# A change to a kernel

A Trainium2 kernel in Tile. Each change is traced through the code before it is run; then its result is given, and at the end why.

## The inputs

From the reference program:

~~~python
D_MODEL = 1024
BATCH = 1
SEQ = 1024
DEPTH = 1
GDN_HEADS = 4
GDN_DK = 128
GDN_DV = 128
CONV_WIDTH = 4
GLA_HEADS = 4
GLA_DK = 128
GLA_DV = 256
GLA_GATE_RANK = 16
GLA_TAU = 16.0
CHUNK = 64
D_FF = 4 * D_MODEL
EPS = 1e-6
GDN_QK = GDN_HEADS * GDN_DK
GDN_V = GDN_HEADS * GDN_DV
GLA_QK = GLA_HEADS * GLA_DK
GLA_V = GLA_HEADS * GLA_DV
IN_SPLITS = (GDN_QK, GDN_QK, GDN_V, GDN_V, GDN_HEADS, GDN_HEADS,
             GLA_QK, GLA_QK, GLA_V, GLA_V, GLA_GATE_RANK,
             D_MODEL, D_MODEL)
IN_COLS = sum(IN_SPLITS)
kernel_name = 'hybrid_gdn_gla_sqrelu_sandwich'
_drawn_inputs = setup_inputs
def setup_inputs(seed: int = 0) -> dict:
    key = jax.random.key(seed)
    ks = jax.random.split(key, 20)
    f32 = jnp.float32
    L, D = DEPTH, D_MODEL
    def normal(k, shape, scale):
        return jax.random.normal(k, shape, f32) * scale
    def gain(k, shape):
        return 1.0 + 0.02 * jax.random.normal(k, shape, f32)
    x = jax.random.normal(ks[0], (BATCH, SEQ, D), f32)
    w_in = normal(ks[1], (L, D, IN_COLS), D ** -0.5)
    conv_w = normal(ks[2], (L, CONV_WIDTH, 2 * GDN_QK + GDN_V), CONV_WIDTH ** -0.5)
    a_log = jnp.log(jax.random.uniform(ks[3], (L, GDN_HEADS), f32, 1.0, 16.0))
    dt = jnp.exp(jax.random.uniform(ks[4], (L, GDN_HEADS), f32, np.log(1e-3), np.log(1e-1)))
    dt_bias = dt + jnp.log(-jnp.expm1(-dt))
    gdn_norm = gain(ks[5], (L, GDN_DV))
    gla_gate_w2 = normal(ks[6], (L, GLA_GATE_RANK, GLA_QK), GLA_GATE_RANK ** -0.5)
    gla_gate_b = normal(ks[7], (L, GLA_QK), 0.01)
    gla_norm = gain(ks[8], (L, GLA_DV))
    w_out_a = normal(ks[9], (L, GDN_V, D), GDN_V ** -0.5)
    w_out_b = normal(ks[10], (L, GLA_V, D), GLA_V ** -0.5)
    w_o = normal(ks[11], (L, D, D), D ** -0.5)
    norm_mix_pre = gain(ks[12], (L, D))
    norm_mix_post = gain(ks[13], (L, D))
    norm_mlp_pre = gain(ks[14], (L, D))
    norm_mlp_post = gain(ks[15], (L, D))
    w_mlp_up = normal(ks[16], (L, D, D_FF), D ** -0.5)
    w_mlp_down = normal(ks[17], (L, D_FF, D), D_FF ** -0.5)
    return {'x': x, 'w_in': w_in, 'conv_w': conv_w, 'a_log': a_log, 'dt_bias': dt_bias,
            'gdn_norm': gdn_norm, 'gla_gate_w2': gla_gate_w2, 'gla_gate_b': gla_gate_b,
            'gla_norm': gla_norm, 'w_out_a': w_out_a, 'w_out_b': w_out_b, 'w_o': w_o,
            'norm_mix_pre': norm_mix_pre, 'norm_mix_post': norm_mix_post,
            'norm_mlp_pre': norm_mlp_pre, 'norm_mlp_post': norm_mlp_post,
            'w_mlp_up': w_mlp_up, 'w_mlp_down': w_mlp_down}
def setup_inputs(seed=0):
    import zlib
    import numpy as np
    out = dict(_drawn_inputs(seed))
    spreads = {}
    factors = {'gdn_norm': 17.31,
     'gla_gate_b': 8.0,
     'gla_norm': 20.397,
     'norm_mix_post': 3.685,
     'norm_mlp_pre': 13.608,
     'norm_mlp_post': 17.882}
    for name, (base, spread) in spreads.items():
        noise = np.random.default_rng([zlib.crc32(name.encode()), seed]).standard_normal(out[name].shape)
        drawn = base * np.exp(spread * noise) if base else spread * noise
        out[name] = __import__('jax').numpy.asarray(drawn.astype(out[name].dtype))
    for name, factor in factors.items():
        out[name] = (out[name] * factor).astype(out[name].dtype)
    return out
~~~

## The kernel

This version passes the check below. Parts that the changes do not touch are left out, as marked.

~~~python
from contextlib import ExitStack
import concourse.bass as bass
import concourse.tile as tile
from concourse import mybir
from concourse._compat import with_exitstack
F32 = mybir.dt.float32
F32R = mybir.dt.float32r
U32 = mybir.dt.uint32
AF = mybir.ActivationFunctionType
ALU = mybir.AluOpType
AX = mybir.AxisListType
PSUM = bass.MemoryType.PSUM
DRAM = bass.MemoryType.DRAM
P = 128
S = 1024
D = 1024
KT = D // P
NTOK = S // P
H = 4
EPS = 1e-6
TAU = 16.0
DFF = 4096
HP = 2000
HPX = 600
HPE = 2000
GTAIL = "7"
GORDER = "k0 v0 r0 k1 v1 r1 k2 v2 r2 k3 v3 r3 g6"
HPM = 1500
LAT = 1.6
CONV = 8.0
NORM = 5.0
INV = 45.0
GPRE = 4.0
ORDER = "v0 d0 q1 z0 g0 v2 g1 q2 g2 q3 z2 g3 g4 g5"
C_AQ, C_AK, C_AV, C_AZ, C_AB, C_AA = 0, 512, 1024, 1536, 2048, 2052
C_BQ, C_BK, C_BV, C_BR, C_GLR = 2056, 2568, 3080, 4104, 5128
C_GA, C_GB = 5144, 6168
class TensorClock:
    def __init__(self, eng):
        self.eng, self.t = eng, 0.0
    def matmul(self, out, lhsT, rhs, start, stop):
        n = 1
        for d in rhs.shape[1:]:
            n *= d
        self.t += n * (1 if rhs.dtype == F32R else 4) / 2400.0
        return self.eng.matmul(out, lhsT, rhs, start=start, stop=stop)
    def transpose(self, out, in_, identity):
        self.t += in_.shape[-1] * 2 / 2400.0
        return self.eng.transpose(out=out, in_=in_, identity=identity)
def drive(T, main, lanes):
# ... lines 51 to 54 left out
    def mark(name):
        ev[name] = T.t
        print('EV',name,round(T.t,1))
    def start_time(pre):
        return max([ev[e] + d for e, d in pre], default=T.t) if all(e in ev for e, _ in pre) else None
    def step(job):
        try:
            job[1] = T.t, next(job[2])
            job[1] = T.t + (job[1][1] or 0.0)
            return True
        except StopIteration:
            mark(job[0])
            return False
    big = None
    while main or big or any(lanes.values()) or cur:
        moved, later = False, []
        for ln, todo in lanes.items():
# ... lines 72 to 76 left out
            if ln in cur:
                if cur[ln][1] <= T.t:
                    if not step(cur[ln]):
                        del cur[ln]
                    moved = True
                    break
                later.append(cur[ln][1])
        if moved:
            continue
        if big is None and main:
# ... lines 87 to 90 left out
            elif t0 is not None:
                later.append(t0)
        if big:
            if not step(big):
# ... lines 95 to 105 left out
):
    nc = tc.nc
    V, A, G, T, SP = nc.vector, nc.scalar, nc.gpsimd, TensorClock(nc.tensor), nc.sync
# ... lines 109 to 111 left out
    const = ctx.enter_context(tc.tile_pool(name="const", bufs=1))
    dram = ctx.enter_context(tc.tile_pool(name="dram", bufs=1, space=DRAM))
    wraw = ctx.enter_context(tc.tile_pool(name="wraw", bufs=4))
    wsp = ctx.enter_context(tc.tile_pool(name="wsp", bufs=3))
    psg = ctx.enter_context(tc.tile_pool(name="psg", bufs=4, space=PSUM))
    psm = ctx.enter_context(tc.tile_pool(name="psm", bufs=1, space=PSUM))
    def gbank():
        return psg.tile([P, 512], F32, tag="g", name="g")
    mturn = [0]
    def mbank(tag=None):
        if tag is None:
            tag = "tlro"[mturn[0] % 4]
            mturn[0] += 1
        return psm.tile([P, 512], F32, tag=tag, name="m" + tag)
    def tt(out, a, b, op, eng=None):
        (eng or V).tensor_tensor(out=out, in0=a, in1=b, op=op)
    def ts(out, a, s1, op0, s2=None, op1=None, eng=None):
        if op1 is None:
            (eng or V).tensor_scalar(out=out, in0=a, scalar1=s1, scalar2=None, op0=op0)
        else:
            (eng or V).tensor_scalar(out=out, in0=a, scalar1=s1, scalar2=s2, op0=op0, op1=op1)
    def stt(out, a, s, b, op0, op1, eng=None):
        (eng or V).scalar_tensor_tensor(out=out, in0=a, scalar=s, in1=b, op0=op0, op1=op1)
    def act(out, a, func, **kw):
        A.activation(out=out, in_=a, func=func, **kw)
    def bc(ap, n):
        return ap.unsqueeze(2).broadcast_to([ap.shape[0], ap.shape[1], n])
    def rsqrt(out, a, scale, bias):
        ts(out, a, scale, ALU.mult, bias, ALU.add, eng=G)
        G.tensor_tensor(out=out, in0=out, in1=mhalf[:, 0:1].broadcast_to(list(out.shape)), op=ALU.pow)
    ones = const.tile([P, P], F32, name="ones")
    G.memset(ones, 1.0)
    mhalf = const.tile([P, 2], F32, name="mhalf")
    for i, e in enumerate((-0.5, 0.5)):
        G.memset(mhalf[:, i:i + 1], e)
    ident = const.tile([P, P], F32, name="ident")
    G.affine_select(out=ident, in_=ones, pattern=[[-1, P]], compare_op=ALU.is_equal, fill=0.0,
                    base=0, channel_multiplier=1)
    upper = const.tile([P, P], F32, name="upper")
    G.affine_select(out=upper, in_=ones, pattern=[[1, P]], compare_op=ALU.is_ge, fill=0.0,
                    base=0, channel_multiplier=-1)
    def row_bc(src, n, name, pool=None):
        t = (pool or const).tile([P, n], F32, name=name)
        SP.dma_start(out=t, in_=src.unsqueeze(0).broadcast_to([P, n]) if len(src.shape) == 1
                     else src.broadcast_to([P, n]))
        return t
    d_oa = dram.tile([H, P, S], F32, name="d_oa")
    d_ob = dram.tile([8, P, S], F32, name="d_ob")
    d_sig = dram.tile([16, P, S], F32, name="d_sig")
    d_x1 = dram.tile([S, D], F32, name="d_x1")
    d_g = dram.tile([H * NTOK, P], F32, name="d_g")
    d_inv = dram.tile([H, NTOK, 4, 32, 32], F32, name="d_inv")
    d_z = dram.tile([H, NTOK, 4, 32, 32], F32, name="d_z")
    def split(raw, shape, pool, tag, bufs=None, eng=None):
        hi = pool.tile(shape, F32R, tag=tag + "h", name=tag + "h", bufs=bufs)
        lo = pool.tile(shape, F32R, tag=tag + "l", name=tag + "l", bufs=bufs)
        with tc.high_priority(offset=HP):
            A.copy(out=hi, in_=raw)
            tt(lo, raw, hi.bitcast(F32), ALU.subtract, eng=eng)
        return hi, lo
    def load_slab(parts, eng=None):
        raw = wraw.tile([P, 2, 256], F32, tag="w", name="w")
        c = 0
        for ap in parts:
            n = ap.shape[2]
            SP.dma_start(out=raw[:, :, c:c + n], in_=ap)
            c += n
        return split(raw, [P, 2, 256], wsp, "w", eng=eng)
    def mm3(ps, lh, ll, rh, rl, first, last):
        T.matmul(ps, lh, rh, start=first, stop=False)
        T.matmul(ps, lh, rl, start=False, stop=False)
        T.matmul(ps, ll, rh, start=False, stop=last)
    def run(gen):
        while True:
            try:
                next(gen)
            except StopIteration as e:
                return e.value
    def gemm_fm(*a, **kw):
        return run(gemm_fm_(*a, **kw))
    def gemm_fm_(slabs, nkt, rhs_hi, rhs_lo, lead=0, load=None, banks=None, pre=()):
        banks = banks or [[gbank() for _ in range(2)] for _ in range(2)]
        wt = dict(enumerate(pre))
        for qt in range(4 if pre else 0):
            ts_, cs_ = slice(qt * 256, qt * 256 + 256), slice(qt % 2 * 256, qt % 2 * 256 + 256)
            for s, (hi, lo) in wt.items():
                for b in range(2):
                    cs = slice(b * P, b * P + P)
                    for k in range(2):
                        kt = 2 * s + k
                        mm3(banks[b][qt // 2][:, cs_], hi[:, k, cs], lo[:, k, cs], rhs_hi[:, kt, ts_], rhs_lo[:, kt, ts_],
                            kt == 0 and qt % 2 == 0, False)
        steps = [(s, (0,)) for s in range(lead)] + [(s, (1,)) for s in range(lead)]
        steps += [(s, (0, 1)) for s in range(lead + len(pre), nkt // 2)]
        for s, us_ in steps:
            if s not in wt:
                wt[s] = (load or load_slab)(slabs(s))
            hi, lo = wt[s]
            for b in range(2):
                for u in us_:
                    for k in range(2):
                        kt = 2 * s + k
                        us = slice(u * 512, u * 512 + 512)
                        cs = slice(b * P, b * P + P)
                        mm3(banks[b][u], hi[:, k, cs], lo[:, k, cs], rhs_hi[:, kt, us], rhs_lo[:, kt, us],
                            kt == 0, kt == nkt - 1)
                        yield
        return banks
# ... lines 220 to 232 left out
    def win_slab(*cols):
        w = 256 // len(cols)
        return lambda s: [win[:, 2 * s:2 * s + 2, c:c + w] for c in cols]
    hp = tc.alloc_tile_pool(name="hp", bufs=1, side="right", reuse_waits="tile")
    hT = hp.tile([P, KT, S], F32R, name="hT")
    hL = hp.tile([P, KT, S], F32R, name="hL")
    sgp = tc.alloc_tile_pool(name="sgp", bufs=2, reuse_waits="tile")
    gp = tc.alloc_tile_pool(name="gp", bufs=1, reuse_waits="tile")
    sm = gp.tile([112, S], F32, name="sm")
    bt = gp.tile([P, NTOK, 8], F32, name="bt")
    grow = gp.tile([32, P], F32, name="grow")
    def g3(name):
        return gp.tile([P, H, NTOK], F32, name=name)
    beta, neg, yv, u_, s_, s2, pl, gr, gc, eg, ef, egl = (g3(n) for n in (
        "beta", "neg", "yv", "u_", "s_", "s2", "pl", "gr", "gc", "eg", "ef", "egl"))
    with tc.tile_pool(name="xp", bufs=3) as xp:
        pre = []
        for t in range(NTOK):
            xt = xp.tile([P, D], F32, tag="xt", name="xt", bufs=NTOK)
            SP.dma_start(out=xt, in_=x2[t * P:(t + 1) * P, :])
            if t == 0:
                wpre = row_bc(norm_mix_pre[0], D, "wpre", xp)
            elif t < 4:
                pre.append(load_slab(win_slab(C_AK, C_AQ)(t - 1), G))
            xn = xp.tile([P, D], F32, tag="xn", name="xn", bufs=2)
            rs = xp.tile([P, 1], F32, tag="rs", name="rs")
            act(xn, xt, AF.Square, accum_out=rs)
            rsqrt(rs, rs, 1.0 / D, EPS)
            stt(xn, xt, rs, wpre, ALU.mult, ALU.mult)
            for g in range(2):
                pt = mbank()
                for k in range(4):
                    T.transpose(out=pt[:, k * P:(k + 1) * P], in_=xn[:, (g * 4 + k) * P:(g * 4 + k + 1) * P],
                                identity=ident)
                pv = pt.rearrange("p (k c) -> p k c", c=P)
                dst = (slice(None), slice(g * 4, g * 4 + 4), slice(t * P, t * P + P))
                A.copy(out=hT[dst], in_=pv)
                tt(hL[dst], pv, hT[dst].bitcast(F32), ALU.subtract)
        vecs = wraw.tile([P, 2, 256], F32, tag="w", name="w")[:, 0, 0:P]
        V.memset(vecs, 0.0)
        SP.dma_start(out=vecs[0:48, :], in_=conv_w[0].rearrange("j (b c) -> (j b) c", c=P))
        SP.dma_start(out=vecs[48:52, :], in_=gla_gate_b[0].rearrange("(b c) -> b c", c=P))
        SP.dma_start(out=vecs[52:53, :], in_=gdn_norm[0:1, :])
        SP.dma_start(out=vecs[53:55, :], in_=gla_norm[0].rearrange("(b c) -> b c", c=P))
        chan = const.tile([P, 55], F32, name="chan")
        vp = mbank()
        T.transpose(out=vp[:, 0:P], in_=vecs, identity=ident)
        V.tensor_copy(out=chan[:, 0:52], in_=vp[:, 0:52])
        ts(chan[:, 52:55], vp[:, 52:55], 0.5, ALU.mult)
        dtb = row_bc(dt_bias[0], H, "dtb")
        nea = row_bc(a_log[0], H, "nea")
        act(nea, nea, AF.Exp)
        ts(nea, nea, -1.0, ALU.mult)
    def decays(cv):
        ws = cv.tile([P, KT, 24], F32, name="ws", tag="Xc")
        SP.dma_start(out=ws[:, :, 0:8], in_=win[:, :, C_AB:C_AB + 8])
        SP.dma_start(out=ws[:, :, 8:24], in_=win[:, :, C_GLR:C_GLR + 16])
        wx = cv.tile([P, KT, P], F32R, name="wx", tag="Ai", bufs=1)
        with tc.high_priority(offset=HP):
            V.memset(wx.bitcast(F32), 0.0)
            for c, r, n in ((0, 0, 8), (8, 32, 16)):
                wv = ws[:, :, c:c + n]
                A.copy(out=wx[:, :, r:r + n], in_=wv)
                tt(wx[:, :, r + 64:r + 64 + n], wv, wx[:, :, r:r + n].bitcast(F32), ALU.subtract)
        for u in range(2):
            us = slice(u * 512, u * 512 + 512)
            ps = gbank()
            for kt in range(KT):
                T.matmul(ps, wx[:, kt, :], hT[:, kt, us], start=kt == 0, stop=False)
                T.matmul(ps, wx[:, kt, :], hL[:, kt, us], start=False, stop=kt == KT - 1)
                yield
            A.copy(out=sm[:, us], in_=ps[0:112, :])
    def decays2():
        for g in range(2):
            yield LAT
            pb = mbank("tl"[g])[:, 0:288].rearrange("p (t c) -> p t c", c=72)
            for t in range(4):
                T.transpose(out=pb[:, t, :], in_=sm[0:72, (g * 4 + t) * P:(g * 4 + t + 1) * P], identity=ident[0:72, 0:72])
            V.tensor_copy(out=bt[:, g * 4:g * 4 + 4, :], in_=pb[:, :, 0:8])
            tt(bt[:, g * 4:g * 4 + 4, :], pb[:, :, 64:72], bt[:, g * 4:g * 4 + 4, :], ALU.add)
        btb = bt[:, :, 0:4].rearrange("p t h -> p h t")
        bta = bt[:, :, 4:8].rearrange("p t h -> p h t")
        act(beta, btb, AF.Tanh, scale=0.5)
        ts(beta, beta, 0.5, ALU.mult, 0.5, ALU.add)
        tt(yv, bta, bc(dtb, NTOK), ALU.add)
        act(u_, yv, AF.Abs)
        act(u_, u_, AF.Exp, scale=-1.0)
        ts(s_, u_, 2.0, ALU.add)
        V.reciprocal(out=s_, in_=s_)
        tt(s_, s_, u_, ALU.mult)
        tt(s2, s_, s_, ALU.mult)
        ts(pl, s2, 2.0 / 17, ALU.mult, 2.0 / 15, ALU.add)
        for c in (13, 11, 9, 7, 5, 3, 1):
            tt(pl, pl, s2, ALU.mult)
            ts(pl, pl, 2.0 / c, ALU.add)
        tt(pl, pl, s_, ALU.mult)
        ts(yv, yv, 0.0, ALU.max)
        tt(gr, yv, pl, ALU.add)
        tt(gr, gr, bc(nea, NTOK), ALU.mult)
        grf = gr.rearrange("p h t -> p (h t)")
        yield 10.0
        pg = mbank("t")
        T.matmul(pg[:, 0:32], upper, grf, start=True, stop=True)
        T.matmul(pg[:, 32:64], ones, grf, start=True, stop=True)
        gcf = gc.rearrange("p h t -> p (h t)")
        V.tensor_copy(out=gcf, in_=pg[:, 0:32])
        act(eg, gc, AF.Exp)
        ts(neg, eg, -1.0, ALU.mult)
        tt(ef, pg[:, 32:64].rearrange("p (h t) -> p h t", t=NTOK), gc, ALU.subtract)
        ts(ef, ef, 0.0, ALU.min)
        act(ef, ef, AF.Exp)
        act(egl, pg[:, 32:64].rearrange("p (h t) -> p h t", t=NTOK), AF.Exp)
        yield LAT
        pgt = mbank("l")
        T.transpose(out=pgt[0:32, 0:P], in_=gcf, identity=ident)
        V.tensor_copy(out=grow, in_=pgt[0:32, 0:P])
        SP.dma_start(out=d_g, in_=grow)
    def conv_block(banks, blk, cv, tag):
        xc = cv.tile([P, 3 + S], F32, tag="xc", name="xc", bufs=2)
        G.memset(xc[:, 0:3], 0.0)
        y = cv.tile([P, S], F32, tag=tag, name=tag, bufs=2)
        def wc(j):
            return chan[:, j * 12 + blk:j * 12 + blk + 1]
        with tc.high_priority(offset=HP):
          for u in range(2):
            A.copy(out=xc[:, 3 + u * 512:3 + u * 512 + 512], in_=banks[u])
            act(y[:, u * 512:u * 512 + 512], banks[u], AF.Copy, scale=wc(3))
        for j in (2, 1, 0):
            stt(y, xc[:, j:j + S], wc(j), y, ALU.mult, ALU.add)
        act(xc[:, 3:3 + S], y, AF.Tanh, scale=0.5)
        stt(y, xc[:, 3:3 + S], 1.0, y, ALU.add, ALU.mult)
        return y
    def t4(ps):
        return ps.rearrange("p (t c) -> p t c", c=P)
    def transpose4(src, u):
        ps = mbank("t")
        for i in range(4):
            c = (u * 4 + i) * P
            T.transpose(out=ps[:, i * P:(i + 1) * P], in_=src[:, c:c + P], identity=ident)
        return t4(ps)
    def gdn_pre(h, qy, ky, vy, cv, mark):
        def sm8(tag):
            return cv.tile([P, NTOK], F32, tag=tag, name=tag, bufs=2)
        def b4(tag, bufs):
            return cv.tile([P, 4, P], F32, tag=tag, name=tag, bufs=bufs)
        ssk, ssq, cw, ncw, irk = (sm8(n) for n in ("ssk", "ssq", "cw", "ncw", "irk"))
        kd, bv, QK, Es = [], [], [], []
        for u in range(2):
            rows = slice(h * 8 + u * 4, h * 8 + u * 4 + 4)
            gb = b4("gb", 1)
            SP.dma_start(out=gb, in_=d_g[rows, :].unsqueeze(0).broadcast_to([P, 4, P]))
            E = b4("E", 2)
            for i in range(4):
                t = u * 4 + i
                act(E[:, i, :], gb[:, i, :], AF.Relu, scale=-1.0, bias=gc[:, h, t:t + 1])
            act(E, E, AF.Exp, scale=-1.0)
            G.affine_select(out=E, in_=E, pattern=[[0, 4], [1, P]], compare_op=ALU.is_ge, fill=0.0,
                            base=0, channel_multiplier=-1)
            Es.append(E)
        C = cv.tile([P, NTOK, P], F32, tag="C", name="C", bufs=2)
        Cd = cv.tile([P, NTOK, 32], F32, tag="Cd", name="Cd", bufs=1)
        for u in range(2):
            us = slice(u * 4, u * 4 + 4)
            if u:
                yield 2 * LAT
            kp = transpose4(ky, u)
            k_ = b4("kd", 4)
            for i in range(4):
                act(k_[:, i, :], kp[:, i, :], AF.Square, accum_out=ssk[:, u * 4 + i:u * 4 + i + 1])
            for i in range(4):
                act(k_[:, i, :], kp[:, i, :], AF.Copy, scale=ef[:, h, u * 4 + i:u * 4 + i + 1])
            kd.append(k_)
            ts(ssk[:, us], ssk[:, us], 4 * EPS, ALU.add)
            V.reciprocal(out=cw[:, us], in_=ssk[:, us])
            tt(cw[:, us], cw[:, us], beta[:, h, us], ALU.mult)
            ts(ncw[:, us], cw[:, us], -1.0, ALU.mult)
            yield 2 * LAT
            ps = t4(mbank("t"))
            for i in range(4):
                t = u * 4 + i
                c = slice(t * P, t * P + P)
                T.matmul(ps[:, i, :], ky[:, c], ky[:, c], start=True, stop=True)
            for i in range(4):
                t = u * 4 + i
                stt(C[:, t, :], ps[:, i, :], ncw[:, t:t + 1], Es[u][:, i, :], ALU.mult, ALU.mult)
        mark("c%d" % h)
        for b in range(4):
            bs = slice(b * 32, b * 32 + 32)
            A.copy(out=Cd[bs], in_=C[bs, :, bs])
        SP.dma_start(out=d_inv[h].rearrange("t b j i -> (b j) t i"), in_=Cd)
        Ai = cv.tile([P, 32, 32], F32, tag="Ai", name="Ai", bufs=1)
        SP.dma_start(out=Ai.rearrange("p j i -> p (j i)"),
                     in_=d_inv[h].rearrange("t b j i -> (t b) (j i)").unsqueeze(1).broadcast_to([32, 4, 1024]))
        V.memset(Ai.rearrange("p j i -> p (j i)")[:, 0:1024:33], 1.0)
        X = cv.tile([P, 8, 32], F32, tag="Xi", name="Xi", bufs=1)
        V.tensor_copy(out=X, in_=iq)
        for i in range(1, 32):
            tmp = cv.tile([P, 8, 32], F32, tag="Xt", name="Xt", bufs=1)
            n = i + 1
            tv = tmp[:, :, 0:n]
            with tc.high_priority(offset=HPX):
                tt(tv, Ai[:, 0:n, i].unsqueeze(1).broadcast_to([P, 8, n]), X[:, :, 0:n], ALU.mult)
                V.tensor_reduce(out=X[:, :, i:i + 1], in_=tv, axis=AX.X, op=ALU.add)
        SP.dma_start(out=d_z[h].rearrange("t b (q c) r -> (t b q) (c r)", q=4), in_=X.rearrange("p c r -> p (c r)"))
        Zc = cv.tile([P, NTOK, 32], F32, tag="Zc", name="Zc", bufs=1)
        SP.dma_start(out=Zc, in_=d_z[h].rearrange("t b c r -> (b c) t r"))
        ts(irk, ssk, 0.25, ALU.mult, eng=G)
        G.tensor_tensor(out=irk, in0=irk, in1=mhalf[:, 1:2].broadcast_to([P, NTOK]), op=ALU.pow)
        for u in range(2):
            us = slice(u * 4, u * 4 + 4)
            E = Es[u]
            rows = slice(h * 8 + u * 4, h * 8 + u * 4 + 4)
            gb = b4("gb", 1)
            SP.dma_start(out=gb, in_=d_g[rows, :].unsqueeze(0).broadcast_to([P, 4, P]))
            yield 2 * LAT
            ps = t4(mbank("t"))
            for i in range(4):
                t = u * 4 + i
                c = slice(t * P, t * P + P)
                T.matmul(ps[:, i, :], ky[:, c], qy[:, c], start=True, stop=True)
            qk_ = b4("QK", 4)
            tt(qk_, ps, E, ALU.mult)
            QK.append(qk_)
            yield LAT
            qp = transpose4(qy, u)
            for i in range(4):
                act(E[:, i, :], qp[:, i, :], AF.Square, accum_out=ssq[:, u * 4 + i:u * 4 + i + 1])
            act(gb, gb, AF.Exp)
            qv = t4(qy[:, u * 512:u * 512 + 512])
            tt(qv, qv, gb, ALU.mult)
            yield 2 * LAT
            vp = transpose4(vy, u)
            v_ = b4("bv", 3)
            for i in range(4):
                act(v_[:, i, :], vp[:, i, :], AF.Copy, scale=irk[:, u * 4 + i:u * 4 + i + 1])
            bv.append(v_)
        mt[h] = dict(h=h, ky=ky, qd=qy, kd=kd, bv=bv, QK=QK, C=C, Zc=Zc, cw=cw, ssq=ssq)
    def gdn_lev(m, cv, pers):
        h, C, Zc = m["h"], m["C"], m["Zc"]
        def b4(tag, bufs):
            return cv.tile([P, 4, P], F32, tag=tag, name=tag, bufs=bufs)
        Xc = cv.tile([P, NTOK, 32], F32, tag="Xc", name="Xc", bufs=1)
        V.transpose(out=Xc.rearrange("p t c -> p (t c)"), in_=Zc.rearrange("p t c -> p (t c)"))
        Z = []
        for u in range(2):
            us = slice(u * 4, u * 4 + 4)
            C1, Xd, Zu = pers
            for b in range(4):
                bs = slice(b * 32, b * 32 + 32)
                V.tensor_copy(out=Xd[bs, :, bs], in_=Xc[bs, us, :])
                A.copy(out=Zu[bs, :, bs], in_=Zc[bs, us, :])
            for o in (0, 64):
                V.tensor_copy(out=C1[o:o + 32, :, o + 32:o + 64], in_=C[o:o + 32, us, o + 32:o + 64])
            yield 2 * LAT
            py = t4(mbank("l"))
            for i in range(4):
                T.matmul(py[:, i, :], C1[:, i, :], Xd[:, i, :], start=True, stop=True)
            Y = b4("Y", 1)
            A.copy(out=Y, in_=py)
            yield LAT
            px = t4(mbank("l"))
            for i in range(4):
                T.matmul(px[:, i, :], Zu[:, i, :], Y[:, i, :], start=True, stop=True)
            X2 = b4("X2", 1)
            tt(X2, px, Xd, ALU.add)
            yield LAT
            pz = t4(mbank("l"))
            for i in range(4):
                T.matmul(pz[:, i, :], Y[:, i, :], Zu[:, i, :], start=True, stop=True)
            Z_ = b4("Z", 4)
            tt(Z_, pz, Zu, ALU.add)
            yield LAT
            py = t4(mbank("l"))
            for i in range(4):
                T.matmul(py[64:128, i, 0:64], C[0:64, u * 4 + i, 64:128], X2[0:64, i, 0:64], start=True, stop=True)
            Y = b4("Y", 1)
            A.copy(out=Y[64:128, :, 0:64], in_=py[64:128, :, 0:64])
            yield LAT
            pz = t4(mbank("l"))
            for i in range(4):
                T.matmul(pz[0:64, i, 0:64], Y[64:128, i, 0:64], Z_[64:128, i, 64:128], start=True, stop=True)
            A.copy(out=Z_[0:64, :, 64:128], in_=pz[0:64, :, 0:64])
            Z.append(Z_)
        m["Z"] = Z
    def gdn_rec(m, zs, cv):
        h, ky, qd, kd, bv, QK, Z, cw, ssq = (m[n] for n in ("h", "ky", "qd", "kd", "bv", "QK", "Z", "cw", "ssq"))
        st = None
        for u in range(2):
            po = t4(mbank("o"))
            for i in range(4):
                t = u * 4 + i
                c = slice(t * P, t * P + P)
                yield LAT
                pr = t4(mbank("r"))
                if st is not None:
                    R = cv.tile([P, P], F32, tag="R", name="R", bufs=2)
                    T.matmul(pr[:, 0, :], ky[:, c], st, start=True, stop=True)
                    with tc.high_priority(offset=HPM):
                        stt(R, pr[:, 0, :], neg[:, h, t:t + 1], bv[u][:, i, :], ALU.mult, ALU.add)
                    yield LAT
                else:
                    R = bv[u][:, i, :]
                T.matmul(pr[:, 1, :], Z[u][:, i, :], R, start=True, stop=True)
                w = cv.tile([P, P], F32, tag="wv", name="wv", bufs=2)
                with tc.high_priority(offset=HPM):
                    ts(w, pr[:, 1, :], cw[:, t:t + 1], ALU.mult)
                yield LAT
                if t < NTOK - 1:
                    T.matmul(pr[:, 2, :], kd[u][:, i, :], w, start=True, stop=True)
                    ns = cv.tile([P, P], F32, tag="st", name="st", bufs=3)
                    with tc.high_priority(offset=HPM):
                        if st is None:
                            V.tensor_copy(out=ns, in_=pr[:, 2, :])
                        else:
                            stt(ns, st, egl[:, h, t:t + 1], pr[:, 2, :], ALU.mult, ALU.add)
                if st is not None:
                    T.matmul(po[:, i, :], qd[:, c], st, start=True, stop=False)
                T.matmul(po[:, i, :], QK[u][:, i, :], w, start=(st is None), stop=True)
                st = ns
            us = slice(u * 4, u * 4 + 4)
            so = cv.tile([P, 4], F32, tag="so", name="so", bufs=2)
            jk = cv.tile([P, 4, P], F32, tag="on", name="jk", bufs=1)
            for i in range(4):
                act(jk[:, i, :], po[:, i, :], AF.Square, accum_out=so[:, i:i + 1])
            q1 = cv.tile([P, 4], F32, tag="q1", name="q1", bufs=2)
            ts(q1, ssq[:, us], 128.0 * EPS, ALU.mult, 512.0 * EPS * EPS, ALU.add, eng=G)
            ts(so, so, 1.0 / 128, ALU.mult, eng=G)
            tt(so, so, q1, ALU.add, eng=G)
            G.tensor_tensor(out=so, in0=so, in1=mhalf[:, 0:1].broadcast_to([P, 4]), op=ALU.pow)
            for i in range(4):
                zv = zs[u][:, i, (h % 2) * P:(h % 2) * P + P]
                stt(zv, po[:, i, :], so[:, i:i + 1], zv, ALU.mult, ALU.mult)
    def gdn_out(h, zs, cv):
        for u in range(2):
            yield LAT
            pt = mbank("t")
            for i in range(4):
                T.transpose(out=pt[:, i * P:(i + 1) * P], in_=zs[u][:, i, (h % 2) * P:(h % 2) * P + P], identity=ident)
            ot = cv.tile([P, 512], F32, tag="on", name="ot", bufs=1)
            act(ot, pt, AF.Copy, scale=chan[:, 52:53])
            SP.dma_start(out=d_oa[h, :, u * 512:u * 512 + 512], in_=ot)
    def z_block(h0):
        zb = yield from gemm_tm_(win_slab(C_AZ + h0 * P), KT, hT, hL)
        zs = [cv.tile([P, 4, 256], F32, tag="zs", name="zs", bufs=2) for _ in range(2)]
        for j in range(4):
            with tc.high_priority(offset=HP):
                zt = zs[j // 2][:, (j % 2) * 2:(j % 2) * 2 + 2, :].rearrange("p t c -> p (t c)")
                act(zt, zb[j], AF.Tanh, scale=0.5)
                stt(zt, zt, 1.0, zb[j], ALU.add, ALU.mult)
        return zs
    def gate_groups(lst):
        for gi in lst:
            banks = yield from gemm_fm_(win_slab(C_GA + gi * 256), KT, hT, hL)
            for b in range(2):
                for u in range(2):
                    sg = sgp.tile([P, 512], F32, tag="sg", name="sg")
                    with tc.high_priority(offset=HPE):
                        act(sg, banks[b][u], AF.Tanh, scale=0.5)
                    ts(sg, sg, 0.5, ALU.mult, 0.5, ALU.add, eng=G)
                    SP.dma_start(out=d_sig[gi * 2 + b, :, u * 512:u * 512 + 512], in_=sg)
    with tc.tile_pool(name="cv", bufs=1, reuse_waits="tile") as cv:
        iq = cv.tile([P, 8, 32], F32, name="iq")
        pers = [cv.tile([P, 4, P], F32, name=f"pers{i}") for i in range(3)]
        for tl in pers:
            G.memset(tl, 0.0)
        d_id = dram.tile([32, 32], F32, name="d_id")
        SP.dma_start(out=d_id, in_=ident[0:32, 0:32])
        SP.dma_start(out=iq.rearrange("p c r -> p (c r)"),
                     in_=d_id.rearrange("(q c) r -> q (c r)", q=4).unsqueeze(0).broadcast_to([32, 4, 256]))
        qkt, vt, zt_, mt = {}, {}, {}, {}
        def qk(h):
            b_ = yield from gemm_fm_(win_slab(C_AK + h * P, C_AQ + h * P), KT, hT, hL, pre=pre if h == 0 else ())
            k_ = conv_block(b_[0], 4 + h, cv, "ck")
            qkt[h] = conv_block(b_[1], h, cv, "cq"), k_
        def vpair(h):
            b_ = yield from gemm_fm_(win_slab(C_AV + h * P), KT, hT, hL)
            vt[h], vt[h + 1] = conv_block(b_[0], 8 + h, cv, "cvv"), conv_block(b_[1], 9 + h, cv, "cvv")
        def zpair(h):
            zt_[h] = yield from z_block(h)
# ... lines 612 to 617 left out
        def pre_job(h):
            return ("p%d" % h, [("q%d" % h, CONV)] * (h > 0) + [("v%d" % (h // 2 * 2), CONV), ("d2", 2.0)],
                    lambda mark: gdn_pre(h, *qkt[h], vt[h], cv, mark))
        def out_job(h):
            return ("t%d" % h, [("r%d" % h, NORM)], lambda mark: gdn_out(h, zt_[h // 2 * 2], cv))
        def rec_job(h):
            return ("r%d" % h, [("l%d" % h, LAT), ("p%d" % h, LAT), ("z%d" % (h // 2 * 2), NORM)],
                    lambda mark: gdn_rec(mt[h], zt_[h // 2 * 2], cv))
        def lev_job(h):
            return ("l%d" % h, [("p%d" % h, 0), ("c%d" % h, INV)], lambda mark: gdn_lev(mt[h], cv, pers))
        with tc.manual_schedule(engines={mybir.EngineType.PE}):
            drive(T, main, {
                "r": [rec_job(h) for h in range(H)],
# ... lines 631 to 634 left out
    with tc.tile_pool(name="gl", bufs=1, reuse_waits="tile") as gl:
        gw2 = gl.tile([112, 512], F32, name="gw2")
# ... lines 637 to 639 left out
        smask = gl.tile([P, 8, 64], F32, name="smask")
        V.memset(smask, 1.0)
        V.memset(smask[:, :, 0:1], 0.0)
        mUi = upper.bitcast(U32).unsqueeze(1).broadcast_to([P, 4, P])
        att = [gl.tile([P, 4, P], F32, name=f"att{i}") for i in range(2)]
        for tl in att:
            G.memset(tl, 0.0)
        ball = gl.tile([P, H, S], F32, name="ball")
        e1s = gl.tile([P, 4, 512], F32, name="e1s")
        def ball_pair(hh):
            lap = ball[:, hh:hh + 2, :].rearrange("p h (u i) -> p (h u) i", u=2)
            for n in range(4):
                h, u = hh + n // 2, n % 2
                yield LAT
                gbias = chan[:, 48 + h:49 + h]
                pl_ = mbank("tlro"[n])
                T.matmul(pl_, gw2[:, h * P:(h + 1) * P], sm[:, u * 512:u * 512 + 512], start=True, stop=True)
                ts(lap[:, n, :], pl_, gbias, ALU.add, 0.0, ALU.min)
                act(e1s[:, n, :], pl_, AF.Abs, bias=gbias)
            act(e1s, e1s, AF.Exp, scale=-1.0)
            act(e1s, e1s, AF.Ln, bias=1.0)
            tt(e1s, lap, e1s, ALU.subtract)
# ... lines 662 to 664 left out
        def gla_gemm(h):
            bqk = yield from gemm_fm_(win_slab(C_BQ + h * P, C_BK + h * P), KT, hT, hL)
            qs, ks = [], []
            for u in range(2):
                q_ = gl.tile([P, 512], F32, tag="gq", name="gq", bufs=4)
                k_ = gl.tile([P, 512], F32, tag="gk", name="gk", bufs=4)
                with tc.high_priority(offset=HPE):
                    A.activation(out=q_, in_=bqk[0][u], func=AF.Copy, scale=float(P) ** -0.5)
                    A.copy(out=k_, in_=bqk[1][u])
                qs.append(q_)
                ks.append(k_)
            qkg[h] = qs, ks
        def gla_v(h):
            bvv = yield from gemm_tm_(win_slab(C_BV + h * 256), KT, hT, hL)
            vs = [gl.tile([P, 4, 256], F32, tag="gv", name="gv", bufs=3) for _ in range(2)]
            for j in range(4):
                with tc.high_priority(offset=HPE):
                    A.copy(out=vs[j // 2][:, (j % 2) * 2:(j % 2) * 2 + 2, :].rearrange("p t c -> p (t c)"), in_=bvv[j])
            vg[h] = vs
        def gla_r(h):
            brr = yield from gemm_tm_(win_slab(C_BR + h * 256), KT, hT, hL)
            rr = [gl.tile([P, 4, 256], F32, tag="gr", name="gr", bufs=4) for _ in range(2)]
            for j in range(4):
                rt3 = rr[j // 2][:, (j % 2) * 2:(j % 2) * 2 + 2, :]
                rt = rt3.rearrange("p t c -> p (t c)")
                with tc.high_priority(offset=HPE):
                    act(rt, brr[j], AF.Tanh, scale=0.5)
                    stt(rt, rt, 1.0, brr[j], ALU.add, ALU.mult)
            rg[h] = rr
        def gla_mix(h, mark):
# ... lines 695 to 697 left out
            for u in range(2):
                us = slice(u * 512, u * 512 + 512)
                def b5(tag, bufs=1):
                    return gl.tile([P, 512], F32, tag=tag, name=tag, bufs=bufs)
                def c8(ap):
                    return ap.rearrange("p (c i) -> p c i", i=64)
                def c4(ap, w):
                    return ap.rearrange("p (t w i) -> p t w i", w=2, i=64)[:, :, w, :]
                bb = ball[:, h, us]
                b8 = c8(bb)
                ebl = gl.tile([P, 8], F32, tag="ebl", name="ebl", bufs=2)
                act(ebl, b8[:, :, 63], AF.Exp, scale=1.0 / TAU)
                ebt = gl.tile([P, 4], F32, tag="ebt", name="ebt", bufs=2)
# ... lines 711 to 724 left out
                qx = gl.tile([P, 4, 64], F32, tag="qx", name="qx", bufs=2)
# ... lines 726 to 733 left out
                kx = gl.tile([P, 4, 64], F32, tag="kx", name="kx", bufs=2)
# ... lines 735 to 739 left out
                kt_ = gl.tile([P, 4, P], F32, tag="kt", name="kt", bufs=2)
# ... lines 741 to 750 left out
                so = gl.tile([P, 4], F32, tag="so", name="so", bufs=2)
                jk = gl.tile([P, 2, 256], F32, tag="ot", name="jk", bufs=1)
                for g in range(2):
# ... lines 754 to 762 left out
                    for j in range(2):
# ... lines 764 to 767 left out
                        if j < nd:
                            ns = gl.tile([P, 256], F32, tag="gs", name="gs", bufs=3)
# ... lines 770 to 787 left out
        def gla_out(h):
            rr = rg[h]
            for u in range(2):
                us = slice(u * 512, u * 512 + 512)
                for e in range(2):
                    yield LAT
                    pt = mbank("t")
                    for i in range(4):
                        T.transpose(out=pt[:, i * P:(i + 1) * P], in_=rr[u][:, i, e * P:(e + 1) * P], identity=ident)
                    ot = gl.tile([P, 512], F32, tag="ot", name="ot", bufs=1)
                    act(ot, pt, AF.Copy, scale=chan[:, 53 + e:54 + e])
                    SP.dma_start(out=d_ob[h * 2 + e, :, us], in_=ot)
# ... lines 800 to 813 left out
        SP.dma_start(out=dbg["oa"], in_=d_oa)
        SP.dma_start(out=dbg["ob"], in_=d_ob)
        SP.dma_start(out=dbg["sig"], in_=d_sig)
    def wview(w, nkt):
        return w.rearrange("(kt p) c -> p kt c", p=P)
    woa, wob, wov = wview(w_out_a[0], 4), wview(w_out_b[0], 8), wview(w_o[0], 8)
    with tc.tile_pool(name="mp", bufs=1, reuse_waits="tile") as mp:
        def load_o(src, n, nm):
            hi = mp.tile([P, n, S], F32R, name=nm + "H")
            lo = mp.tile([P, n, S], F32R, name=nm + "L")
            for k in range(n):
                for u in range(2):
                    us = slice(u * 512, u * 512 + 512)
                    raw = mp.tile([P, 512], F32, tag="oraw", name="oraw", bufs=2)
                    SP.dma_start(out=raw, in_=src[k, :, us])
                    with tc.high_priority(offset=HP):
                        A.copy(out=hi[:, k, us], in_=raw)
                        tt(lo[:, k, us], raw, hi[:, k, us].bitcast(F32), ALU.subtract)
            return hi, lo
# ... lines 833 to 837 left out
        bot = tc.alloc_tile_pool(name="bot", bufs=2, side="right", reuse_waits="tile")
        def big():
            return bot.tile([P, 8, S], F32R, tag="big", name="big")
        mgH, mgL = big(), big()
        for c in range(4):
            def sl(w):
                return lambda s: [w[:, 2 * s:2 * s + 2, c * 256:c * 256 + 256]]
            ya = gemm_fm(sl(woa), 4, oaH, oaL)
            ga = {}
            for b in range(2):
                for u in range(2):
                    sg = mp.tile([P, 512], F32, tag="sa", name="sa", bufs=4)
# ... lines 850 to 853 left out
            for b in range(2):
                for u in range(2):
                    us = slice(u * 512, u * 512 + 512)
                    sg = mp.tile([P, 512], F32, tag="sb", name="sb", bufs=2)
# ... lines 858 to 862 left out
    def load_slab512(ap, pool, tag, bufs=None):
        raw = wraw.tile([P, 2, 256], F32, tag="w", name="w")
        raw_ = raw.rearrange("p k c -> p (k c)")
        SP.dma_start(out=raw_ if len(ap.shape) == 2 else raw, in_=ap)
        raw = raw_
        return split(raw, [P, 512], pool, tag, bufs)
    sgp.release()
    hp2 = ctx.enter_context(tc.tile_pool(name="hp2", bufs=1, reuse_waits="tile"))
    h2H = hp2.tile([P, KT, S], F32R, name="h2H")
    h2L = hp2.tile([P, KT, S], F32R, name="h2L")
    with tc.tile_pool(name="op", bufs=1, reuse_waits="tile") as op:
        wpost = row_bc(norm_mix_post[0], D, "wpost", op)
        wpre2 = row_bc(norm_mlp_pre[0], D, "wpre2", op)
        for u in range(2):
            ms, s2s = [], []
            for i in range(4):
                ms.append(op.tile([P, D], F32, tag="m", name="m", bufs=5))
                s2s.append(op.tile([P, 2], F32, tag="s2", name="s2", bufs=5))
# ... lines 881 to 891 left out
            for i in range(4):
                t = u * 4 + i
                tsl = slice(t * P, t * P + P)
                rs = op.tile([P, 1], F32, tag="rs", name="rs", bufs=3)
# ... lines 896 to 898 left out
                xt = op.tile([P, D], F32, tag="xt", name="xt", bufs=2)
# ... lines 900 to 903 left out
                rs = op.tile([P, 1], F32, tag="rs", name="rs", bufs=3)
# ... lines 905 to 916 left out
    with tc.tile_pool(name="ml", bufs=1, reuse_waits="tile") as ml:
        acc = ml.tile([P, NTOK, D], F32, name="acc")
        wup = wview(w_mlp_up[0], 8)
        wdn = wview(w_mlp_down[0], 32)
        NG = DFF // 512
        ub = {}
        def up(g, a):
            if a == 0:
                ub[g] = big()
            U = ub[g]
# ... lines 927 to 935 left out
            for b in range(2):
                for u in range(2):
                    us = slice(u * 512, u * 512 + 512)
                    r = ml.tile([P, 512], F32, tag="r", name="r", bufs=2)
# ... lines 940 to 943 left out
        def down(g, c):
            U = ub[g]
# ... lines 946 to 962 left out
        sums = ml.tile([P, NTOK, 2], F32, name="sums")
        def half_sum(t, c):
            cs = slice(c * 512, c * 512 + 512)
            act(fin[:, 1 + c, t % 2 * 512:t % 2 * 512 + 512], acc[:, t, cs], AF.Square,
                accum_out=sums[:, t, c:c + 1])
            tt(acc[:, t, cs], acc[:, t, cs], wpost2[:, cs], ALU.mult)
        def final(t):
# ... lines 970 to 972 left out
            rs = ml.tile([P, 1], F32, tag="rs", name="rs", bufs=2)
# ... lines 974 to 997 left out
_INS = ['x', 'w_in', 'conv_w', 'a_log', 'dt_bias', 'gdn_norm', 'gla_gate_w2', 'gla_gate_b', 'gla_norm',
        'w_out_a', 'w_out_b', 'w_o', 'norm_mix_pre', 'norm_mix_post', 'norm_mlp_pre', 'norm_mlp_post',
        'w_mlp_up', 'w_mlp_down']
_OUTS = [((1, 1024, 1024), 'float32')]
def kernel(**inputs):
# ... lines 1003 to 1009 left out
    for name in _INS:
        a = _np.ascontiguousarray(inputs[name])
        arrays[f"in_{name}_dram"] = a
        args.append(nc.dram_tensor(f"in_{name}_dram", a.shape, _mybir.dt.from_np(a.dtype), kind="ExternalInput").ap())
    for i, (shape, dtype) in enumerate(_OUTS):
        dt = _mybir.dt.from_np(_np.dtype(dtype))
        args.append(nc.dram_tensor(f"out_{i}_dram", shape, dt, kind="ExternalOutput").ap())
# ... lines 1017 to 1022 left out
~~~

## The check

Each version is built for the chip and then run in the instruction-level simulator with its race detector on. The run must end, and the outputs must be finite and agree with the reference within bounds. A version can fail by a data race, a semaphore race, a deadlock, NaN or inf, wrong values, a read of memory that it has not written, or a refusal by the build. The simulator fills memory that was never written with NaN and refuses most reads of bytes that still belong to an earlier tile. Tile gives a tile its slot at its first write; tiles of one tag take their slots in the order in which the code first writes them, while other ready work may be reordered; a deadlock over slots is found when the kernel is built.

## Change 1, to the kernel above

~~~diff
--- before.py
+++ after.py
@@ -243,8 +243,8 @@
     grow = gp.tile([32, P], F32, name="grow")
     def g3(name):
         return gp.tile([P, H, NTOK], F32, name=name)
-    beta, neg, yv, u_, s_, s2, pl, gr, gc, eg, ef, egl = (g3(n) for n in (
-        "beta", "neg", "yv", "u_", "s_", "s2", "pl", "gr", "gc", "eg", "ef", "egl"))
+    beta, yv, u_, s_, s2, pl, gr, gc, eg, ef, egl = (g3(n) for n in (
+        "beta", "yv", "u_", "s_", "s2", "pl", "gr", "gc", "eg", "ef", "egl"))
     with tc.tile_pool(name="xp", bufs=3) as xp:
         pre = []
         for t in range(NTOK):
@@ -337,7 +337,6 @@
         gcf = gc.rearrange("p h t -> p (h t)")
         V.tensor_copy(out=gcf, in_=pg[:, 0:32])
         act(eg, gc, AF.Exp)
-        ts(neg, eg, -1.0, ALU.mult)
         tt(ef, pg[:, 32:64].rearrange("p (h t) -> p h t", t=NTOK), gc, ALU.subtract)
         ts(ef, ef, 0.0, ALU.min)
         act(ef, ef, AF.Exp)
@@ -376,7 +375,7 @@
         def b4(tag, bufs):
             return cv.tile([P, 4, P], F32, tag=tag, name=tag, bufs=bufs)
         ssk, ssq, cw, ncw, irk = (sm8(n) for n in ("ssk", "ssq", "cw", "ncw", "irk"))
-        kd, bv, QK, Es = [], [], [], []
+        kd, kg, bv, QK, Es = [], [], [], [], []
         for u in range(2):
             rows = slice(h * 8 + u * 4, h * 8 + u * 4 + 4)
             gb = b4("gb", 1)
@@ -402,6 +401,10 @@
             for i in range(4):
                 act(k_[:, i, :], kp[:, i, :], AF.Copy, scale=ef[:, h, u * 4 + i:u * 4 + i + 1])
             kd.append(k_)
+            kg_ = b4("kg", 3)
+            for i in range(4):
+                act(kg_[:, i, :], kp[:, i, :], AF.Copy, scale=eg[:, h, u * 4 + i:u * 4 + i + 1])
+            kg.append(kg_)
             ts(ssk[:, us], ssk[:, us], 4 * EPS, ALU.add)
             V.reciprocal(out=cw[:, us], in_=ssk[:, us])
             tt(cw[:, us], cw[:, us], beta[:, h, us], ALU.mult)
@@ -466,14 +469,13 @@
             for i in range(4):
                 act(v_[:, i, :], vp[:, i, :], AF.Copy, scale=irk[:, u * 4 + i:u * 4 + i + 1])
             bv.append(v_)
-        mt[h] = dict(h=h, ky=ky, qd=qy, kd=kd, bv=bv, QK=QK, C=C, Zc=Zc, cw=cw, ssq=ssq)
+        mt[h] = dict(h=h, ky=ky, qd=qy, kd=kd, kg=kg, bv=bv, QK=QK, C=C, Zc=Zc, cw=cw, ncw=ncw, ssq=ssq)
     def gdn_lev(m, cv, pers):
-        h, C, Zc = m["h"], m["C"], m["Zc"]
+        h, C, Zc, ky, kg, bv, cw = (m[n] for n in ("h", "C", "Zc", "ky", "kg", "bv", "cw"))
         def b4(tag, bufs):
             return cv.tile([P, 4, P], F32, tag=tag, name=tag, bufs=bufs)
         Xc = cv.tile([P, NTOK, 32], F32, tag="Xc", name="Xc", bufs=1)
         V.transpose(out=Xc.rearrange("p t c -> p (t c)"), in_=Zc.rearrange("p t c -> p (t c)"))
-        Z = []
         for u in range(2):
             us = slice(u * 4, u * 4 + 4)
             C1, Xd, Zu = pers
@@ -499,7 +501,7 @@
             pz = t4(mbank("l"))
             for i in range(4):
                 T.matmul(pz[:, i, :], Y[:, i, :], Zu[:, i, :], start=True, stop=True)
-            Z_ = b4("Z", 4)
+            Z_ = b4("Z", 2)
             tt(Z_, pz, Zu, ALU.add)
             yield LAT
             py = t4(mbank("l"))
@@ -512,10 +514,20 @@
             for i in range(4):
                 T.matmul(pz[0:64, i, 0:64], Y[64:128, i, 0:64], Z_[64:128, i, 64:128], start=True, stop=True)
             A.copy(out=Z_[0:64, :, 64:128], in_=pz[0:64, :, 0:64])
-            Z.append(Z_)
-        m["Z"] = Z
+            yield LAT
+            pu = t4(mbank("l"))
+            for i in range(4):
+                T.matmul(pu[:, i, :], Z_[:, i, :], bv[u][:, i, :], start=True, stop=True)
+            for i in range(4):
+                t = u * 4 + i
+                act(bv[u][:, i, :], pu[:, i, :], AF.Copy, scale=cw[:, t:t + 1])
+            yield 1.3 * LAT
+            pw = mbank("l")
+            for i in range(4):
+                T.matmul(pw[:, i * P:i * P + P], kg[u][:, i, :], Z_[:, i, :], start=True, stop=True)
+            A.copy(out=ky[:, u * 512:u * 512 + 512], in_=pw)
     def gdn_rec(m, zs, cv):
-        h, ky, qd, kd, bv, QK, Z, cw, ssq = (m[n] for n in ("h", "ky", "qd", "kd", "bv", "QK", "Z", "cw", "ssq"))
+        h, kx, qd, kd, U, QK, ncw, ssq = (m[n] for n in ("h", "ky", "qd", "kd", "bv", "QK", "ncw", "ssq"))
         st = None
         for u in range(2):
             po = t4(mbank("o"))
@@ -525,26 +537,21 @@
                 yield LAT
                 pr = t4(mbank("r"))
                 if st is not None:
-                    R = cv.tile([P, P], F32, tag="R", name="R", bufs=2)
-                    T.matmul(pr[:, 0, :], ky[:, c], st, start=True, stop=True)
+                    T.matmul(pr[:, 0, :], kx[:, c], st, start=True, stop=True)
+                    w = cv.tile([P, P], F32, tag="wv", name="wv", bufs=2)
                     with tc.high_priority(offset=HPM):
-                        stt(R, pr[:, 0, :], neg[:, h, t:t + 1], bv[u][:, i, :], ALU.mult, ALU.add)
+                        stt(w, pr[:, 0, :], ncw[:, t:t + 1], U[u][:, i, :], ALU.mult, ALU.add)
                     yield LAT
                 else:
-                    R = bv[u][:, i, :]
-                T.matmul(pr[:, 1, :], Z[u][:, i, :], R, start=True, stop=True)
-                w = cv.tile([P, P], F32, tag="wv", name="wv", bufs=2)
-                with tc.high_priority(offset=HPM):
-                    ts(w, pr[:, 1, :], cw[:, t:t + 1], ALU.mult)
-                yield LAT
+                    w = U[u][:, i, :]
                 if t < NTOK - 1:
-                    T.matmul(pr[:, 2, :], kd[u][:, i, :], w, start=True, stop=True)
+                    T.matmul(pr[:, 1, :], kd[u][:, i, :], w, start=True, stop=True)
                     ns = cv.tile([P, P], F32, tag="st", name="st", bufs=3)
                     with tc.high_priority(offset=HPM):
                         if st is None:
-                            V.tensor_copy(out=ns, in_=pr[:, 2, :])
+                            V.tensor_copy(out=ns, in_=pr[:, 1, :])
                         else:
-                            stt(ns, st, egl[:, h, t:t + 1], pr[:, 2, :], ALU.mult, ALU.add)
+                            stt(ns, st, egl[:, h, t:t + 1], pr[:, 1, :], ALU.mult, ALU.add)
                 if st is not None:
                     T.matmul(po[:, i, :], qd[:, c], st, start=True, stop=False)
                 T.matmul(po[:, i, :], QK[u][:, i, :], w, start=(st is None), stop=True)
~~~

### Trace

1. Hunks in order.
- `g3` list: `neg` is removed from pool `gp`.
- `decays2`: `ts(neg, eg, -1.0, ...)` is removed.
- `gdn_pre`: new list `kg`.
- `gdn_pre`: new tag `kg`, `[P,4,P]` fp32, bufs 3, written by ScalarE from PSUM `kp` (tag "t") with scale `eg`.
- `mt[h]` gains `kg` and `ncw`; `gdn_lev` takes `ky, kg, bv, cw`; list `Z` goes.
- Tag `Z` goes from bufs 4 to 2.
- `gdn_lev`: new banks `pu` and `pw` (tag "l"); `bv[u]` and `ky` are overwritten.
- `gdn_rec`: tag `R` and the `Z` matmul go; `w` is built from `ncw` and `U`; bank slice 2 becomes 1.

2. Algebra. A matmul gives `lhsT.T @ rhs`.
- Old: `R = bv - eg*(ky^T st)` and `w[j] = cw[j] * sum_i Z[i,j] R[i]`.
- New `pu[j,v] = sum_i Z[i,j] bv[i,v]`, scaled on partition j by `cw[:, t:t+1]`, is U.
- `kg[i,d] = eg[i]*k[i,d]`, since `kp` has tokens on partitions and `eg[:, h, t]` is per token.
- `pw[d,j] = sum_i kg[i,d] Z[i,j]`, copied to `ky[:, u*512 + i*128 + j]`, which is column block `c` for `t = u*4+i`.
- In `gdn_rec`, `pr0[j,v] = sum_d kx[d,j] st[d,v] = sum_i Z[i,j] eg[i] (k_i . st)`. Then `w = pr0*ncw + U = cw*(Z^T bv - Z^T(eg*k st))`, equal to the old w.
- At t=0, `w = U[0][:,0,:]`, equal to the old `cw * Z^T bv`. At t=7 no `ns` is made, and `po` still gets `qd@st` and then `QK@w`.
The values agree.

3. Writers before readers.
- `eg` is written in `decays2` by `act(eg, gc, AF.Exp)`, and `pre_job` waits on "d2".
- `ncw[:, us]` is written for u=0 and u=1 in `gdn_pre`.
- `Z_` is written whole by `tt(Z_, pz, Zu, ALU.add)` and patched by the copy into `[0:64, :, 64:128]` before `pu` is traced.
- `lev_job` has `("p%d" % h, 0)`, so `bv` and `cw` exist and every `gdn_pre` read of the old `ky` (the transposes, `ky@ky`, `ky@qy`) is traced before the overwrite. Tile orders the write after those reads.
- `rec_job` waits on "l%d", so `kx` and `U` are read after they are rewritten.
- `neg` has no remaining reader in the printed lines.

4. In-place `bv`. Four matmuls read `bv[u][:, i, :]` into `pu`; four ScalarE copies then write the same tile. Each copy depends on `pu`, and Tile tracks the write-after-read. Bank "l" has one slot, so `pw` waits for the copies out of `pu`. Those need only `cw` and `pu`, so no cycle forms there. All operands are fp32, ScalarE reads PSUM and writes SBUF, and each matmul has `start=True, stop=True` on its own 128 columns.

5. PSUM in `gdn_rec`. `pr[:,0,:]` is read by VectorE into `w`; `pr[:,1,:]` needs `w`, so it follows that read. The `po` groups are unchanged in flags: `start=True` on `qd@st`, then `start=False` with no other `start` in bank "o" between them.

6. Slots of `Z` (bufs 2). Each `Z_` is now last read by the `pw` matmuls of its own u. The third `Z_` (head 1, u=0) needs the slot of head 0, u=0, whose readers stand earlier in the TensorE order. This closes.

7. Slots of `kg` (bufs 3), with TensorE order fixed by `tc.manual_schedule`. Write order: kg(0,0), kg(0,1), kg(1,0), kg(1,1), and so on. kg(1,1) needs the slot of kg(0,0), released after the `pw` matmuls of lev0, u=0. The write of kg(1,1) reads `kp` in bank "t", one slot. The next TensorE user of "t", the `ky@ky` matmul of pre1, u=1, waits for that write. Question: is that matmul traced before `pw` of lev0, u=0? If so, TensorE stalls ahead of the instruction that frees the slot.

8. Clock of `drive`. fp32 matmul of 128 columns costs 0.213; an fp32r matmul of 512 columns costs the same. A full gemm is 8 kt x 2 x 2 x 3 x 0.213 = 20.5. `ORDER` runs v0 d0 q1 z0 g0 v2 and so on.
- d0 costs 32 x 0.213 = 6.8; call its end 0. q1 ends near 20.5 plus lane work, so pre1 may start near 30 (`CONV` 8).
- `decays2` has yields 1.6+1.6+10+1.6, about 15, so pre0 starts near 17.
- pre0 reaches `mark("c0")` after yields 3.2+3.2+3.2 and 2.6 of TensorE time: about 30. It ends after 2 x (3.2+1.6+3.2) = 16 more plus work: about 50.
- lev0 starts at c0 + `INV` 45, about 75. Its `pw` for u=0 comes after yields 3.2 + 5 x 1.6 + 2.1, about 13, plus work: about 92.
- pre1, if it follows pre0 in one lane with only the printed conditions (q1, v0, d2), starts near 50 and reaches the u=1 `ky@ky` matmul about 12 later, near 62. That is well before 92.

9. Does a constant of the passing code contradict this overlap? `kd` has bufs 4, `QK` bufs 4, `C` bufs 2, and `sm8` bufs 2: two heads live at once, so pre(h+1) is meant to overlap lev(h). `bv` has bufs 3 in the same one-slot "t" pattern: bv(1,1) needs bv(0,0), released after rec0 reaches t=3. That write is the last act of pre1, with no further "t" user inside pre1. By the clock of step 8, pre1 would end near 85, while rec0 starts near 112. The next "t" user is out0 (after r0) or pre2. kd(2,0) with bufs 4 forces pre2 after rec0 u=0 in any passing order, so bv at 3 is consistent with pre1 running early. The count is resolved: `kg` differs because its fourth write is in the middle of pre1, followed 3.2 later by a "t" matmul.

10. A further constraint on pre1: `Ai`, `Xi`, `Zc` have bufs 1. Zc(1) needs lev0's reads of Zc(0), which come after c1 in pre1 and hold only a DMA, not TensorE. They do not force pre1 late. The lane lists (lines 631 to 634) and the lane start in `drive` (72 to 76) are left out, so an extra condition or a shared lane for pre and lev cannot be seen.

11. Space in `cv`, per partition: `kg` adds 3 x 2048 = 6144 B; `Z` frees 4096 B; `R` frees 1024 B; `neg` frees 128 B. Net growth is about 0.9 KiB, and the total cannot be formed. The choice of 3 for `kg` fits a tight budget.

12. Other lifetimes. Tag `ck` (bufs 2) still lives until rec(h). `ncw` now lives until rec(h) ends, as `cw` did before, with the same bufs 2. Removing the middle `yield LAT` shortens rec and lengthens lev by about 7 per u, shifting rec later by about 11 and its end by little.

13. Weighing. Algebra, operands and first writes close. The open place is `kg` with 3 slots: by the printed start conditions, pre1's u=1 matmul into bank "t" precedes lev0's `pw`, so kg(1,1) waits on `pw`, `pw` sits behind that matmul in the fixed TensorE order, and the matmul waits on kg(1,1)'s read of `kp`. Such a slot cycle is found at build. A space refusal is possible but less supported. The forecast is a deadlock.

Verdict before the run: it deadlocks (chance of passing: 36 in 100).

### Result

The version deadlocked.

~~~text
DeadlockException: Deadlock detected!
Tile xc_2662 (needed by I-2663, InstMemset from kernel.py::351) is waiting for a slot of tag 'xc' (without tag= or offset=, a tile's tag is its name) of pool 'cv' (bufs=2); all of that tag's slots are held by xc_2064, xc_2076.
Tile gb_1805 (needed by I-1806, InstDMACopy from kernel.py::449) is waiting for a slot of tag 'gb' (without tag= or offset=, a tile's tag is its name) of pool 'cv' (bufs=1); all of that tag's slots are held by gb_1738.
Tile kg_1591 (needed by I-1592, InstActivation from kernel.py::136) is waiting for a slot of tag 'kg' (without tag= or offset=, a tile's tag is its name) of pool 'cv' (bufs=3); all of that tag's slots are held by kg_1006, kg_1104, kg_1523.
Tile Xi_2931 (needed by I-2932, InstTensorCopy from kernel.py::431) is waiting for a slot of tag 'Xi' (without tag= or offset=, a tile's tag is its name) of pool 'cv' (bufs=1); all of that tag's slots are held by Xi_1638.
Tile wh_1972 (needed by I-1974, InstTensorCopy from kernel.py::169) is waiting for a slot of tag 'wh' (without tag= or offset=, a tile's tag is its name) of pool 'wsp' (bufs=3); all of that tag's slots are held by wh_1614, wh_1867, wh_1917.
Tile mt_1621 (needed by I-1622, InstMatmult from kernel.py::46) is waiting for a slot of tag 't' of pool 'psm' (bufs=1); all of that tag's slots are held by mt_1577.
Tile w_2203 (needed by I-2204, InstDMACopy from kernel.py::177) is waiting for a slot of tag 'w' (without tag= or offset=, a tile's tag is its name) of pool 'wraw' (bufs=4); all of that tag's slots are held by w_1970, w_2014, w_2092, w_2149.
If the tiles on a line above must be live at the same time, raise bufs= for their tag or give some of them another tag.
  line 1024, in kernel: with _tile.TileContext(nc) as tc:
~~~

## Trying a fix

Step 7 found this fault. kg_1591 is kg(1,1), refused by kg_1006, kg_1104 and kg_1523 at bufs=3; mt_1621 is the matmul stalled behind mt_1577. Two heads need four `kg` slots. One `Z` slot suffices and pays for the fourth, as its last readers are each half's `pw` matmuls.

~~~diff
--- before.py
+++ after.py
@@ -402,5 +402,5 @@
                 act(k_[:, i, :], kp[:, i, :], AF.Copy, scale=ef[:, h, u * 4 + i:u * 4 + i + 1])
             kd.append(k_)
-            kg_ = b4("kg", 3)
+            kg_ = b4("kg", 4)
             for i in range(4):
                 act(kg_[:, i, :], kp[:, i, :], AF.Copy, scale=eg[:, h, u * 4 + i:u * 4 + i + 1])
@@ -502,5 +502,5 @@
             for i in range(4):
                 T.matmul(pz[:, i, :], Y[:, i, :], Zu[:, i, :], start=True, stop=True)
-            Z_ = b4("Z", 2)
+            Z_ = b4("Z", 1)
             tt(Z_, pz, Zu, ALU.add)
             yield LAT
~~~

With four slots kg(1,1) is written without waiting for `pw`, so bank "t" frees. The next `Z_` waits only for `pw` matmuls earlier in the TensorE order. The space of `cv` equals the failing version's. The risk is `bv` at 3: lev1's `pu` for u=1 now needs bv(1,1), which waits for rec0 at t=3. The estimated clock puts rec0 first, near 126 against 145, so a pass is likelier. Chance of passing: 74 in 100.

The patched version passed the check.

The pass confirms the two hunks together; neither was run alone, and the patched version was not run on a chip. The patch cures the fault. `Z` at one slot gives up no overlap, since `pz` already waits for bank "l" behind `pw`. `mt_1621` is a tile, and its matmul is I-1622. "waits only" holds for the slot: the write also needs `pz`. The 126 and 145 rest on guessed lane lines.

## Why change 1 failed

A tag may have fewer slots than the tiles that overlapping jobs want at once, as `bv` has, but under `tc.manual_schedule` no write that waits for a slot may hold up a matmul standing ahead of the one that frees it. The rule comes from the message and the code. Before the change, `kd`, written from the same `kp`, was protected by `b4("kd", 4)`, and no `kg` existed. A fourth `kg` slot is the cure.

On a chip. The build stops while the instructions are being ordered, so no program exists and nothing reaches a chip.

The trace in hindsight. Steps 7 and 8 found the cycle and placed its matmuls rightly. Step 8 rested on left-out lane lists and `drive`, as step 10 admits; the message bears out the order. Step 12 is false in "lengthens lev by about 7 per u": added yields 1.6 + 2.08 plus eight matmuls at 0.213 give 5.4. Step 11 is false in counting the 128 B of `neg` under `cv`: `neg` lay in pool `gp`, so `cv` grows by 6144 - 4096 - 1024 = 1024 B. The patched version keeps that total and passed, so space was not a fault, and the values that step 2 derived agree with the reference.

To carry over. When a new tagged tile is written in one job and last read in a later job under a fixed TensorE order, count its tiles live across overlapping jobs against `bufs`, and check whether the write that waits for a slot holds up anything, such as the only slot of a PSUM tag here, that a matmul ahead of the releasing matmul needs.
